# A change to a kernel

A Trainium2 kernel in Tile. Each change is traced through the code before it is run; then its result is given, and at the end why.

## The inputs

From the reference program:

~~~python
D_MODEL = 1024
BATCH = 1
SEQ = 2048
DEPTH = 1
DEC_BATCH = 8
DEC_SEQ = 16
PAST_LEN = 1024
CHUNK = 64
D_SSM = D_MODEL // 2
SSM_CH = 16
SSM_GROUPS = D_SSM // SSM_CH
SSM_STATE = 64
D_ATTN = D_MODEL - D_SSM
HEAD_DIM = 64
N_HEADS = D_ATTN // HEAD_DIM
PAST_CHUNKS = 8
BAND = PAST_CHUNKS + 1
REL_CLIP = 128
N_REL = 2 * REL_CLIP + 1
EPS = 1e-6
NEG_INF = -1e30
DT_MIN = 1e-3
DT_MAX = 1e-1
SPLITS = [D_SSM, 2 * D_SSM, 2 * D_SSM + D_ATTN, 2 * D_SSM + 2 * D_ATTN, 2 * D_SSM + 3 * D_ATTN]
D_IN = 2 * D_SSM + 4 * D_ATTN
kernel_name = "hymba_s5_chunkband_stream_step"
_drawn_inputs = setup_inputs
def setup_inputs(seed: int = 0) -> dict:
    key = jax.random.key(seed)
    ks = jax.random.split(key, 24)
    f32 = jnp.float32
    kv_rows = min(PAST_CHUNKS * CHUNK, PAST_LEN)
    nrm = lambda k, shp: jax.random.normal(k, shp, f32)
    a_im_base = math.pi * jnp.arange(SSM_STATE, dtype=f32)
    return {
        "x_prompt": nrm(ks[0], (BATCH, SEQ, D_MODEL)),
        "x_sample": nrm(ks[1], (DEC_BATCH, DEC_SEQ, D_MODEL)),
        "cache_k": nrm(ks[2], (DEPTH, DEC_BATCH, kv_rows, N_HEADS, HEAD_DIM)),
        "cache_v": nrm(ks[3], (DEPTH, DEC_BATCH, kv_rows, N_HEADS, HEAD_DIM)),
        "state_ssm_re": 0.1 * nrm(ks[4], (DEPTH, DEC_BATCH, SSM_GROUPS, SSM_STATE)),
        "state_ssm_im": 0.1 * nrm(ks[5], (DEPTH, DEC_BATCH, SSM_GROUPS, SSM_STATE)),
        "norm_gain": 1.0 + 0.05 * nrm(ks[6], (DEPTH, D_MODEL)),
        "w_in": nrm(ks[7], (DEPTH, D_MODEL, D_IN)) * D_MODEL ** -0.5,
        "ssm_a_re": -0.5 + 0.01 * nrm(ks[8], (DEPTH, SSM_GROUPS, SSM_STATE)),
        "ssm_a_im": a_im_base + 0.01 * nrm(ks[9], (DEPTH, SSM_GROUPS, SSM_STATE)),
        "ssm_b_re": nrm(ks[10], (DEPTH, SSM_GROUPS, SSM_STATE, SSM_CH)) * (2 * SSM_CH) ** -0.5,
        "ssm_b_im": nrm(ks[11], (DEPTH, SSM_GROUPS, SSM_STATE, SSM_CH)) * (2 * SSM_CH) ** -0.5,
        "ssm_c_re": nrm(ks[12], (DEPTH, SSM_GROUPS, SSM_CH, SSM_STATE)) * SSM_STATE ** -0.5,
        "ssm_c_im": nrm(ks[13], (DEPTH, SSM_GROUPS, SSM_CH, SSM_STATE)) * SSM_STATE ** -0.5,
        "ssm_d": nrm(ks[14], (DEPTH, SSM_GROUPS, SSM_CH)),
        "ssm_log_dt": jax.random.uniform(ks[15], (DEPTH, SSM_GROUPS), f32, math.log(DT_MIN), math.log(DT_MAX)),
        "w_glu": nrm(ks[16], (DEPTH, D_SSM, 2 * D_SSM)) * D_SSM ** -0.5,
        "q_norm_gain": 1.0 + 0.05 * nrm(ks[17], (DEPTH, HEAD_DIM)),
        "k_norm_gain": 1.0 + 0.05 * nrm(ks[18], (DEPTH, HEAD_DIM)),
        "rel_bias": 0.1 * nrm(ks[19], (DEPTH, N_HEADS, N_REL)),
        "w_out": nrm(ks[20], (DEPTH, D_MODEL, D_MODEL)) * D_MODEL ** -0.5,
    }
def setup_inputs(seed=0):
    import zlib
    import numpy as np
    out = dict(_drawn_inputs(seed))
    spreads = {}
    factors = {'ssm_a_re': 3.896,
     'ssm_c_re': 4.059,
     'ssm_c_im': 3.899,
     'q_norm_gain': 8.0,
     'rel_bias': 8.0}
    for name, (base, spread) in spreads.items():
        noise = np.random.default_rng([zlib.crc32(name.encode()), seed]).standard_normal(out[name].shape)
        drawn = base * np.exp(spread * noise) if base else spread * noise
        out[name] = __import__('jax').numpy.asarray(drawn.astype(out[name].dtype))
    for name, factor in factors.items():
        out[name] = (out[name] * factor).astype(out[name].dtype)
    return out
~~~

## The kernel

This version passes the check below. Parts that the changes do not touch are left out, as marked.

~~~python
import math
from contextlib import ExitStack
import concourse.bass as bass
import concourse.tile as tile
from concourse import mybir
F32 = mybir.dt.float32
F32R = mybir.dt.float32r
I32 = mybir.dt.int32
AF = mybir.ActivationFunctionType
OP = mybir.AluOpType
AX = mybir.AxisListType
PSUM = bass.MemoryType.PSUM
DRAM = bass.MemoryType.DRAM
NT = 17
TILES = [16] + list(range(16))
NG, CH, NS = 32, 16, 64
# ... lines 17 to 26 left out
def fv(ap):
    return ap.bitcast(F32)
def ap_of(t, offset, pat):
    return bass.AP(tensor=t.tensor, offset=t.offset + offset, ap=pat)
class Build:
# ... lines 32 to 35 left out
    def pool(self, st, name, bufs=1, side="left", space=None):
        kw = {"name": name, "bufs": bufs}
        if space is not None:
            kw["space"] = space
        if space is not DRAM:
            kw["side"] = side
        return st.enter_context(self.tc.tile_pool(**kw))
    def consts(self, st):
# ... lines 44 to 46 left out
        self.pst = self.pool(st, "pst", bufs=1, space=PSUM)
        d = self.pool(st, "dram", space=DRAM)
        self.u_d = d.tile([NT * 128, 512], F32, name="u_d")
        self.y_d = d.tile([NT * 128, 512], F32, name="y_d")
# ... lines 51 to 54 left out
        self.ga_d = d.tile([NT * 128, 512], F32, name="ga_d")
        self.gs_d = d.tile([NT * 128, 512], F32, name="gs_d")
        self.mt_d = d.tile([NT, 128, 8, 128], F32, name="mt_d")
# ... lines 58 to 71 left out
        self.ss = c.tile([128, NT], F32, name="ss")
        self.rstd = c.tile([128, NT], F32, name="rstd")
        self.hrstd = c.tile([128, NT], F32, name="hrstd")
# ... lines 75 to 86 left out
    def open_fg(self, st):
# ... lines 88 to 92 left out
        for ps in range(3):
            for gi in range(2):
                c = 512 * self.NAMES.index(self.PASSES[ps][gi])
                self.chunks += [((ps, gi, k), I["w_in"][128 * k:128 * k + 128, c:c + 512], k) for k in range(8)]
# ... lines 97 to 112 left out
    def conv_w(self):
# ... lines 114 to 117 left out
        raw = self.raws.pop(n)
        hi = self.wp.tile([128, 512], F32R, tag="whi", name="whi", bufs=16)
        lo = self.wp.tile([128, 512], F32R, tag="wlo", name="wlo", bufs=16)
        if k is None:
            nc.scalar.activation(out=hi, in_=raw, func=AF.Copy)
            nc.vector.tensor_sub(lo, raw, fv(hi))
        else:
            gcol = self.gain[:, k:k + 1]
            nc.scalar.activation(out=hi, in_=raw, func=AF.Copy, scale=gcol)
            nc.vector.scalar_tensor_tensor(lo, raw, gcol, fv(hi), op0=OP.mult, op1=OP.subtract)
        self.W[key] = (hi, lo)
# ... lines 129 to 131 left out
    def tick(self):
        self.step += 1
        while self.cq and self.step >= self.cq[0]:
            self.cq.pop(0)
            self.conv_w()
        while self.later and self.later[0][0] <= self.step:
            self.later.pop(0)[2]()
    def defer(self, n, fn):
        self.nd += 1
        self.later.append((self.step + n, self.nd, fn))
        self.later.sort(key=lambda e: e[:2])
# ... lines 143 to 148 left out
    def inproj(self):
# ... lines 150 to 155 left out
        seq = [(ps, t) for ps in range(3) for t in TILES]
# ... lines 157 to 161 left out
        def dma_h(i):
            if i >= len(seq):
                return
            ps, t = seq[i]
            raw = hp.tile([128, 8, 128], F32, tag="xraw", name="xraw", bufs=1)
            nc.sync.dma_start(raw, I["xT"][t])
            XR[i] = raw, load_tok(t) if ps == 0 else None
# ... lines 169 to 174 left out
        def conv_h(i):
            raw = XR[i][0]
            hi = hp.tile([128, 8, 128], F32R, tag="hhi", name="hhi")
            lo = hp.tile([128, 8, 128], F32R, tag="hlo", name="hlo")
            nc.scalar.activation(out=hi, in_=raw, func=AF.Copy)
            def rest():
                nc.vector.tensor_sub(lo, raw, fv(hi))
                xt = XR.pop(i)[1]
                if xt is not None:
                    sumsq(seq[i][1], xt)
                dma_h(i + 1)
            self.defer(2, rest)
            return hi, lo
        def rows(t):
            return slice(t * 128, (t + 1) * 128)
        def store(n, dst, src):
            self.defer(n, lambda: nc.sync.dma_start(dst, src))
        def ev_plain(g, t, z):
            r = self.rstd[:, t:t + 1]
            if g == "v" and t < 16:
                w = ev.tile([128, NH, 2, 64], F32R, tag="vhl", name="vhl", bufs=1)
                z3 = z.rearrange("p (h d) -> p h d", h=NH)
                nc.scalar.activation(out=w[:, :, 0], in_=z3, func=AF.Copy, scale=r)
                self.defer(1, lambda: nc.vector.scalar_tensor_tensor(w[:, :, 1], z3, r, fv(w[:, :, 0]), op0=OP.mult,
                                                                     op1=OP.subtract))
                store(4, self.vp_d[rows(t)], fv(w))
# ... lines 201 to 203 left out
            if g == "u":
                nc.scalar.activation(out=o, in_=z, func=AF.Copy, scale=r)
# ... lines 206 to 210 left out
                else:
                    store(3, self.vs_d, o)
                    store(3, self.O["vs"], o)
        def ev_norm(g, t, z):
            r = self.rstd[:, t:t + 1]
            zs = ev.tile([128, 512], F32, tag="zs", name="zs")
            sq = ev.tile([128, 512], F32, tag="sq", name="sq", bufs=1)
            s8 = ev.tile([128, 8], F32, tag="s8", name="s8")
            nc.scalar.activation(out=sq, in_=z, func=AF.Square, scale=r)
            nc.scalar.activation(out=zs, in_=z, func=AF.Copy, scale=r)
            z3 = zs.rearrange("p (h d) -> p h d", h=8)
            def power():
                nc.vector.tensor_reduce(s8, sq.rearrange("p (h d) -> p h d", h=8), axis=AX.X, op=OP.add)
                nc.gpsimd.tensor_scalar(s8, s8, 1.0 / 64, EPS, op0=OP.mult, op1=OP.add)
                nc.gpsimd.tensor_tensor(out=s8, in0=s8, in1=self.nhalf, op=OP.pow)
            def scale():
                nc.vector.tensor_mul(z3, z3, s8[:, :, None].to_broadcast([128, 8, 64]))
                if g == "k" and t >= 12:
                    o = ev.tile([128, 512], F32, tag="plain", name="plain")
                    nc.gpsimd.tensor_tensor(out=o.rearrange("p (h d) -> p h d", h=8), in0=z3,
                                            in1=self.kgrow[:, None, :].to_broadcast([128, 8, 64]), op=OP.mult)
                    store(4, self.O["kp"][(t - 12) * 128:(t - 11) * 128] if t < 16 else self.O["ks"], o)
            def turn():
                pt = self.pst.tile([128, 4, 128], F32, tag="tr", name="pt")
                for m in range(4):
                    nc.tensor.transpose(pt[:, m], zs[:, m * 128:(m + 1) * 128], self.ident)
                gcol = (self.kg2 if g == "k" else self.qg2)[:, 0:1]
                if t == 16:
                    o = ev.tile([128, 4, 128], F32, tag="kt", name="kt", bufs=1)
                    nc.scalar.activation(out=o, in_=pt, func=AF.Copy, scale=gcol)
                    store(2, self.ksd if g == "k" else self.qsd, o)
                    return
                hi = ev.tile([128, 4, 128], F32R, tag="kt", name="kth", bufs=1)
                lo = ev.tile([128, 4, 128], F32R, tag="ktl", name="ktl", bufs=1)
                nc.scalar.activation(out=hi, in_=pt, func=AF.Copy, scale=gcol)
                self.defer(2, lambda: nc.vector.scalar_tensor_tensor(lo, pt, gcol, fv(hi), op0=OP.mult,
                                                                     op1=OP.subtract))
                for x, o in enumerate((hi, lo)):
# ... lines 249 to 256 stand in the diff
            o = ev.tile([128, 512], F32, tag="plain", name="plain")
            h = self.hrstd[:, t:t + 1]
            nc.scalar.activation(out=th, in_=z, func=AF.Tanh, scale=h)
            nc.vector.tensor_scalar(xs, z, h, None, op0=OP.mult)
            self.defer(1, lambda: nc.vector.scalar_tensor_tensor(o, th, 1.0, xs, op0=OP.add, op1=OP.mult))
            def put():
                nc.sync.dma_start((self.ga_d if g == "ga" else self.gs_d)[rows(t)], o)
                self.flags[g, t] = True
            self.defer(4, put)
        EV = {"u": ev_plain, "v": ev_plain, "k": ev_norm, "q": ev_norm, "ga": ev_silu, "gs": ev_silu}
        x0 = ExitStack()
        p0 = self.pool(x0, "x0")
        raw = [p0.tile([128, 8, 128], F32, name=f"raw{j}") for j in range(2)]
        tok = [p0.tile([128, 1024], F32, name=f"tok{j}") for j in range(2)]
        H0 = [[hp.tile([128, 8, 128], F32R, tag=f"h{x}", name=f"h{x}") for x in ("hi", "lo")] for _ in range(2)]
        def quarter(j, q):
            c = slice(2 * q, 2 * q + 2)
            hi, lo = H0[j]
            nc.scalar.activation(out=hi[:, c], in_=raw[j][:, c], func=AF.Copy)
            nc.vector.tensor_sub(lo[:, c], raw[j][:, c], fv(hi[:, c]))
        n = 0
        for q in range(4):
            for j in range(2):
                nc.sync.dma_start(raw[j][:, 2 * q:2 * q + 2], I["xT"][TILES[j]][:, 2 * q:2 * q + 2])
                if n < self.NR:
                    self.load_w(n)
                    n += 1
        warm = self.pst.tile([128, 4, 128], F32, tag="tr", name="warm")
        for _ in range(self.WARM):
            nc.tensor.transpose(warm[:, 0], self.ident, self.ident)
        for q in range(4):
            for j in range(2):
                quarter(j, q)
                self.conv_w()
                if q == 0:
                    nc.sync.dma_start(tok[j], x3[TILES[j]])
        z0 = [self.psm.tile([128, 512], F32, tag="mm", name="z"),
              self.pst.tile([128, 4, 128], F32, tag="tr", name="z0").rearrange("p a b -> p (a b)")]
# ... lines 295 to 316 left out
        for ps in range(3):
            for ti, t in enumerate(TILES):
                if ps == 0 and ti < 2:
                    continue
                last = ti == NT - 1
                if last:
                    self.due(self.step + 4, 1.25, 16 if ps < 2 else 8)
                for gi in range(2):
                    g = passes[ps][gi]
                    z = self.psm.tile([128, 512], F32, tag="mm", name="z")
                    for k in range(8):
                        self.busy = bool(self.cq)
                        self.mm3(z, hs[0][:, k], hs[1][:, k], W[ps, gi, k], k == 0, k == 7)
                        if gi == 0 and k == 1:
                            if ps == 2 and last:
                                while not self.flags.get("y"):
                                    yield 500
                                self.glu_load(TILES[0])
                            else:
                                nxt = conv_h(ps * NT + ti + 1)
                        self.tick()
                        if ps == 2 and last and gi == 1 and k == 3:
# ... lines 339 to 343 left out
            if ps == 0:
                xst.close()
            if ps == 0:
                self.defer(2, lambda: self.flags.update(u=True))
    def exp_dve(self, pool, out, x, w):
# ... lines 349 to 358 left out
        ts(k, k, MAGIC, None, op0=OP.subtract)
# ... lines 360 to 372 left out
        stt(out, p, 1.0, fv(ki), op0=OP.add, op1=OP.mult)
        yield self.C_PREP
    def s5(self):
# ... lines 376 to 380 left out
        ps = self.pool(st, "s5ps", side="right", space=PSUM)
# ... lines 382 to 406 left out
        pst = ExitStack()
        pp = self.pool(pst, "s5p", side="right")
# ... lines 409 to 438 left out
        lh = fv(lhr)
        ll, a, ra, e, th, tl = tiny("ll"), tiny("a"), tiny("ra"), tiny("e"), tiny("th"), tiny("tl")
        tt(ll, li, lh, op=OP.subtract)
        ts(a, lh, ch, None, op0=OP.mult)
        ts(ra, a, MAGIC, MAGIC, op0=OP.add, op1=OP.subtract)
        yield self.C_PREP
        tt(a, a, ra, op=OP.subtract)
# ... lines 446 to 452 left out
        ts(th, th, MAGIC12, MAGIC12, op0=OP.add, op1=OP.subtract)
        tt(tl, a, th, op=OP.subtract)
# ... lines 455 to 458 left out
        for lo, n, base, step in ((0, 9, 0, 1), (9, 16, 8, 8), (25, 16, 0, 128)):
            nc.gpsimd.iota(NV[:, lo:lo + n], pattern=[[step, n]], base=base, channel_multiplier=0,
# ... lines 461 to 468 left out
        ts(r, f, MAGIC, MAGIC, op0=OP.add, op1=OP.subtract)
        yield 500
        tt(f, f, r, op=OP.subtract)
# ... lines 472 to 476 left out
        for out, sft in ((g, 0.0), (f, 0.25)):
# ... lines 478 to 480 left out
            ts(r, f, MAGIC, MAGIC, op0=OP.add, op1=OP.subtract)
            yield 500
            tt(r, f, r, op=OP.subtract)
# ... lines 484 to 486 left out
            nc.scalar.activation(out=out, in_=r, func=AF.Sin, scale=2.0 * math.pi)
# ... lines 488 to 508 left out
        ts(nr, ArD[:, :, 1], 1.0, None, op0=OP.subtract)
# ... lines 510 to 523 left out
        tt(fi, fi, t0, op=OP.subtract)
# ... lines 525 to 540 left out
        tt(Xs, Xs, T1, op=OP.subtract)
# ... lines 542 to 552 left out
        tt(AH0s, AH0s, T2, op=OP.subtract)
        yield 500
        pst.close()
        while not self.flags.get("u"):
# ... lines 557 to 559 left out
        for i in range(2):
            t = cp2 = mp.tile([128, GB, 128], F32, name=f"T{i}", bufs=1)
            nc.gpsimd.memset(t, 0.0)
            Tm.append(t)
# ... lines 564 to 566 left out
        def build_a(b):
# ... lines 568 to 573 left out
            tt(ca, ca, tmp, op=OP.subtract)
# ... lines 575 to 583 left out
        def build_b(b):
            gs = slice(b * GB, (b + 1) * GB)
            pv = ps.tile([128, GB, 128], F32, tag="ut", name="pv")
# ... lines 587 to 589 left out
            nc.scalar.activation(out=vb, in_=pv, func=AF.Copy)
            VB[b] = vb
        def build_c(b):
            pk = ps.tile([16, GB, 128], F32, tag="ut", name="pk")
# ... lines 594 to 602 left out
        def build_e(b):
            kr = KR.pop(b)
# ... lines 605 to 609 left out
        U, P, UT, HP = {}, {}, {}, {}
# ... lines 611 to 615 left out
        def perm_u(b, i):
            n = BLK[i][1]
            u = U.pop((b, i))
            o = mp.tile([128, GB, L, CH], F32, tag="P", name="P")
            src = u[0:n].rearrange("p j (g h) -> p g j h", g=GB)
            nc.scalar.activation(out=o[0:n], in_=src, func=AF.Copy)
            P[b, i] = o.rearrange("p g j h -> p g (j h)")
        def step_a(b, i):
# ... lines 624 to 630 left out
            p = ps.tile([128, GB, 128], F32, tag="ut", name="ut")
            o = P.pop((b, i))
            for g in range(GB):
                nc.tensor.transpose(p[:, g, 0:n], o[0:n, g], self.ident[0:n, 0:n])
            nc.scalar.activation(out=UT[b][:, :, c0:c0 + n], in_=p[:, :, 0:n], func=AF.Copy)
# ... lines 636 to 644 left out
        def tables(q):
# ... lines 646 to 655 left out
            gtt(out=co, in0=co, in1=tmp, op=OP.subtract)
# ... lines 657 to 664 left out
        def step_b1(b, g):
            v = ps.tile([128, 272], F32, tag="v", name="v", bufs=2)
            nc.tensor.matmul(v, VB[b][:, g], UT[b][:, g], start=True, stop=True)
            VV[b, g] = v
        def step_swap(b, g):
            v = VV[b, g]
            vs = mp.tile([128, 272], F32, tag="vs", name="vs")
            nc.scalar.activation(out=vs[0:64], in_=v[64:128], func=AF.Copy)
            nc.scalar.activation(out=vs[64:128], in_=v[0:64], func=AF.Copy)
            VV[b, g] = v, vs
        def step_rot(b, g):
            q = b * GB + g
            v, vs = VV.pop((b, g))
            co, si = TB.pop(q)
# ... lines 679 to 694 left out
        def step_gs(b, g):
            G, co, si = GG[b, g]
            Gs = mp.tile([128, 256], F32, tag="Gs", name="Gs", bufs=1)
            nc.scalar.activation(out=Gs[0:64], in_=G[64:128], func=AF.Copy)
            nc.scalar.activation(out=Gs[64:128], in_=G[0:64], func=AF.Copy)
            GG[b, g] = G, Gs, co, si
        def step_h(b, g):
            q = b * GB + g
            G, Gs, co, si = GG.pop((b, g))
# ... lines 704 to 707 left out
            tt(HP[b][:, g, 1:257], t3, t4, op=OP.subtract)
            nc.vector.tensor_copy(FINp[:, q:q + 1], HP[b][:, g, 256:257])
        def step_c(b, i):
            c0, n = BLK[i]
            p = ps.tile([128, GB, 128], F32, tag="y", name="y", bufs=2)
# ... lines 713 to 721 left out
        def step_y(b, i):
            c0, n = BLK[i]
            y = YS.pop((b, i))
            nc.sync.dma_start(y4[c0:c0 + n, :, b * GB * CH:(b + 1) * GB * CH], y[0:n])
        SL = self.SL_S5
# ... lines 727 to 729 left out
        for q in range(2):
            for _ in tables(q):
                yield 2 * SL
        perm_u(0, 0)
        build_b(0)
        yield SL
        for n in range(3):
            if n == 1:
                build_d(0)
            feed(n)
            if n == 0:
                build_c(0)
            if n == 2:
                build_e(0)
            yield SL
        for b in range(NBATCH):
            nx = b + 1 < NBATCH
            for sl in range(6):
                if 2 <= sl:
                    step_gs(b, sl - 2)
                if sl < 4:
                    step_b1(b, sl)
                    step_swap(b, sl)
                if 1 <= sl < 5:
                    step_rot(b, sl - 1)
                if b and 1 <= sl < 4:
                    step_y(b - 1, sl - 1)
                yield SL
                if 2 <= sl:
                    step_h(b, sl - 2)
                q = b * GB + sl
                tg = tables(q + 2) if sl < 4 and q + 2 < NG else iter(())
                next(tg, None)
                if b and sl < 3:
                    step_c(b - 1, sl)
                if nx:
                    if sl == 0:
                        build_a(b + 1)
                    if sl == 3:
                        build_b(b + 1)
                        yield SL
                    if sl == 4:
# ... lines 772 to 777 stand in the diff
                        build_e(b + 1)
                yield SL
                for _ in tg:
                    pass
        for i in range(3):
            step_c(NBATCH - 1, i)
            yield 1740
            step_y(NBATCH - 1, i)
        pf = ps.tile([32, 128], F32, tag="ut", name="pf")
        nc.tensor.transpose(pf, FINp, self.ident)
        of = mp.tile([32, 128], F32, tag="bt", name="of", bufs=1)
        nc.vector.tensor_copy(of, pf)
# ... lines 790 to 802 stand in the diff
        nc, I = self.nc, self.I
        self.st_line = ExitStack()
        c = self.pool(self.st_line, "line", side="right")
        self.rl = c.tile([NH, 768], F32, name="rl")
        self.rr = c.tile([NH, 257], F32, name="rr")
        nc.gpsimd.dma_start(self.rr, I["rel"])
    def bias_rows(self):
        nc, rl, rr = self.nc, self.rl, self.rr
        nc.vector.tensor_scalar(self.qg2, self.qg2, -0.125, None, op0=OP.mult)
        nc.vector.tensor_scalar(rl[:, 511:768], rr, -1.0, None, op0=OP.mult)
        nc.vector.tensor_scalar(rl[:, 0:511], rr[:, 0:1].to_broadcast([NH, 511]), -1.0, None, op0=OP.mult)
        nc.gpsimd.dma_start(self.rl_d, rl)
        self.st_line.close()
        yield 600
        for h in range(NH):
            nc.gpsimd.dma_start(self.tl_d[h], ap_of(self.rl_d, 768 * h, [[0, 128], [1, 767]]))
            yield 1000
    def decode(self):
        nc, I = self.nc, self.I
        st = ExitStack()
        p = self.pool(st, "dec", side="right", bufs=2)
        ps = self.pool(st, "decps", side="right", space=PSUM)
        Dn = p.tile([128, 528], F32, name="Dn", bufs=1)
        nc.sync.dma_start(Dn, ap_of(self.tl_d, 127, [[128 * 767, NH], [766, 16], [1, 528]]))
        kts = p.tile([128, 4, 128], F32, name="kts", bufs=1)
        nc.sync.dma_start(kts, self.ksd)
        qbd = p.tile([128, 4, NB, 32], F32, name="qbd", bufs=1)
        nc.gpsimd.memset(qbd, 0.0)
        for s in range(2):
            r = slice(64 * s, 64 * s + 64)
            nc.sync.dma_start(qbd[r, :, :, 16 * s:16 * s + 16].rearrange("p m b i -> p (m b) i"),
                              self.qsd[r].rearrange("p m (b i) -> p (m b) i", b=NB))
        m0 = p.tile([128, 1], F32, name="m0", bufs=1)
        m1 = p.tile([128, 1], F32, name="m1", bufs=1)
        nc.vector.tensor_reduce(m0, self.ident.rearrange("p (m s i) -> p s m i", m=4, s=2)[:, 0], axis=AX.XY, op=OP.add)
        nc.vector.tensor_scalar(m1, m0, -1.0, 1.0, op0=OP.mult, op1=OP.add)
        KV, SM, PT = {}, {}, {}
        KC = {}
# ... lines 841 to 853 left out
        def qk(b):
            kc = KC.pop(b)
            s = ps.tile([128, 2, 512], F32, tag="s", name="s")
# ... lines 857 to 866 left out
            nc.vector.tensor_tensor_reduce(out=sn.rearrange("p (a k) -> p a k", a=2), in0=s[:, :, 0:264],
                                           in1=Dn.rearrange("p (a k) -> p a k", a=2), scale=1.0, scalar=3e38,
                                           op0=OP.add, op1=OP.min, accum_out=mn[:, 0:1])
            SM[b] = sn, mn
        def soft(b):
            sn, mn = SM[b]
            pr = p.tile([128, 528], F32, tag="pr", name="pr")
            nc.scalar.activation(out=pr, in_=sn, func=AF.Exp, scale=-1.0, bias=mn[:, 0:1], accum_out=mn[:, 1:2])
            nc.vector.reciprocal(out=mn[:, 1:2], in_=mn[:, 1:2])
            nc.vector.tensor_mul(mn[:, 2:3], mn[:, 1:2], m0)
            nc.vector.tensor_mul(mn[:, 3:4], mn[:, 1:2], m1)
            SM[b] = pr, mn
        def tr(b):
            pr, mn = SM[b]
            t = ps.tile([128, 8, 128], F32, tag="pt", name="pt")
            for k in range(4):
                nc.tensor.transpose(t[:, k], pr[:, 128 * k:128 * k + 128], self.ident)
            nc.tensor.transpose(t[0:16, 4], pr[:, 512:528], self.ident)
            o = p.tile([128, 5, 128], F32, tag="pts", name="pts")
            nc.scalar.activation(out=o[:, 0:4], in_=t[:, 0:4], func=AF.Copy)
            nc.vector.tensor_copy(o[0:16, 4], t[0:16, 4])
            PT[b] = o
        def pv(b):
            vc, vn, ga = KV.pop(b)
            t = PT.pop(b)
            pr, mn = SM.pop(b)
            o = ps.tile([128, 128], F32, tag="o", name="o")
            for m in range(4):
                r = slice(32 * m, 32 * m + 32)
                c = slice(128 * m, 128 * m + 128)
                tp = (0, 32 * m)
                for k in range(4):
                    nc.tensor.matmul(o[r], t[:, k, r], vc[:, k, c], start=(k == 0), stop=False, tile_position=tp)
                nc.tensor.matmul(o[r], t[0:16, 4, r], vn[0:16, c], start=False, stop=True, tile_position=tp)
            od = p.tile([128, 64], F32, tag="od", name="od")
            nc.vector.tensor_scalar(od, o[:, 0:64], mn[:, 2:3], None, op0=OP.mult)
            nc.vector.scalar_tensor_tensor(od, o[:, 64:128], mn[:, 3:4], od, op0=OP.mult, op1=OP.add)
            nc.vector.tensor_mul(od, od, ga)
# ... lines 905 to 911 stand in the diff
                load_k(i + 2)
                yield 1100
            if 0 <= i - 1 < NB:
                soft(i - 1)
            if 0 <= i - 2 < NB:
                tr(i - 2)
                yield 550
            if 0 <= i - 3 < NB:
                pv(i - 3)
                yield 1400
            if 0 <= i - 1 < NB:
                load_v(i - 1)
        mt = p.tile([128, 512], F32, tag="mt", name="mt", bufs=1)
        nc.sync.dma_start(mt, self.ms_d)
        yield 7000
        t = ps.tile([128, 8, 128], F32, tag="pt", name="pt")
        for k in range(4):
            nc.tensor.transpose(t[:, k], mt[:, 128 * k:128 * k + 128], self.ident)
        o = p.tile([128, 5, 128], F32, tag="pts", name="pts")
        nc.scalar.activation(out=o[:, 0:4], in_=t[:, 0:4], func=AF.Copy)
        nc.sync.dma_start(self.mt_d[16, :, 4:8, :], o[:, 0:4])
        yield 430
        st.close()
    def attention(self):
        nc, I = self.nc, self.I
        st = ExitStack()
        p = self.pool(st, "att", side="right", bufs=2)
        ps = self.pool(st, "attps", side="right", space=PSUM)
        NP = 8
        sub = nc.gpsimd.tensor_tensor
        KS, Q, VB, BI, GA = {}, {}, {}, {}, {}
        S, PR, PT, SUM, OT, GT = {}, {}, {}, {}, {}, {}
        starts = [sum(self.GROUPS[:i]) for i in range(len(self.GROUPS))]
        base = [max(0, b - 2) for b in starts]
        width = max(b + n - o for b, n, o in zip(starts, self.GROUPS, base)) * 256
        grp = {P: g for g, b in enumerate(starts) for P in range(b, b + self.GROUPS[g])}
        units = [(m, P) for g, b in enumerate(starts) for m in range(4) for P in range(b, b + self.GROUPS[g])]
        jobs, need = [], []
        for m, P in units:
            g = grp[P]
            first = P == starts[g]
            for B in range(base[g] if first else P, P + 1):
                jobs.append((m, g, B, (m, P) if B == P else None))
            need.append(len(jobs))
# ... lines 956 to 961 left out
        def load(n):
# ... lines 963 to 969 left out
            for x in range(2):
                nc.sync.dma_start(fv(KS[g, m][64 * x:64 * x + 64, :, off:off + 256]), rows(self.kt_d, x))
            if u is not None:
                Q[u] = []
                for x in range(2):
                    q = p.tile([128, 2, 256], F32R, tag=f"q{x}", name=f"q{x}", bufs=3)
                    for c in range(2):
                        nc.sync.dma_start(fv(q[64 * c:64 * c + 64]), rows(self.qt_d, x))
                    Q[u].append(q)
            v = p.tile([128, 2, 2, 128], F32R, tag="vhl", name="vhl", bufs=7)
            nc.sync.dma_start(fv(v), self.vp_d[cols, 2 * m:2 * m + 2].rearrange("(t p) s x d -> p t s (x d)", p=128))
            VB[g, m, B] = v
        def load_ga(u):
            m, P = u
            ga = p.tile([128, 2, 128], F32, tag="ga", name="ga", bufs=3)
            nc.sync.dma_start(ga, self.ga_d[256 * P:256 * P + 256, 128 * m:128 * m + 128]
                              .rearrange("(t p) e -> p t e", p=128))
            GA[u] = ga
        def span(i):
            return max(0, i - 4), i + 1
        def qk(x):
            m, P, s, a = x
            i = 2 * P + a
            k0, k1 = span(i)
            n = (k1 - k0) * 128
            parts = [(0, n)] if n <= 512 else [(0, 320), (320, 320)]
            ps_s = ps.tile([128, 2, 512], F32, tag="s", name="s")
            ks = KS[grp[P], m][:, s]
            key = 128 * k0 - 256 * base[grp[P]]
            for bank, (c0, w) in enumerate(parts):
                for j, qq in enumerate(Q[m, P]):
                    nc.tensor.matmul(ps_s[:, bank, 0:w], qq[:, s, 128 * a:128 * a + 128],
                                     ks[:, key + c0:key + c0 + w], start=(j == 0), stop=(j == 1))
            sn = p.tile([128, 640], F32, tag="sn", name="sn", bufs=3)
            mn = p.tile([128, 1], F32, tag="mn", name="mn")
            b = BI[2 * m + s][:, 640 - n:640]
            if len(parts) == 2:
                o, i0, i1 = (sn.rearrange("p (a k) -> p a k", a=2), ps_s[:, :, 0:320],
                             b.rearrange("p (a k) -> p a k", a=2))
            else:
                o, i0, i1 = sn[:, 0:n], ps_s[:, 0, 0:n], b
            nc.vector.tensor_tensor_reduce(out=o, in0=i0, in1=i1, scale=1.0, scalar=3e38, op0=OP.add, op1=OP.min,
                                           accum_out=mn)
            S[x] = sn, mn, n
        def soft(x):
            m, P, s, a = x
            sn, mn, n = S.pop(x)
            if (m, P) not in SUM:
                SUM[m, P] = p.tile([128, 2, 2], F32, tag="sum", name="sum", bufs=3)
# ... lines 1019 to 1031 stand in the diff
            j = k0 - (2 * P - 4)
            n = k1 - k0
            h, l = (v[:, j:j + n, a, :] for v in PT[m, P, s])
            nc.scalar.activation(out=h, in_=t[:, 0:n], func=AF.Copy)
            post.append(lambda: nc.vector.tensor_tensor(out=l, in0=t[:, 0:n], in1=fv(h), op=OP.subtract))
        def pv(x):
            m, P, s = x
            o = ps.tile([128, 2, 128], F32, tag="o", name="o")
            w0 = 2 * P - 4
            kts = [2 * P] + [k for k in range(max(0, w0), 2 * P + 2) if k != 2 * P]
            hl = PT.pop(x)
            for n, k in enumerate(kts):
                a0, a1 = (0, 1) if k == w0 else ((1, 2) if k == 2 * P + 1 else (0, 2))
                w = VB[grp[P], m, k // 2][:, k % 2, s, :]
                for j, t in enumerate(hl):
                    nc.tensor.matmul(o[:, a0:a1], w, t[:, k - w0, a0:a1, :], start=(n == 0 and j == 0),
                                     stop=(n == len(kts) - 1 and j == 1), skip_group_check=True)
            if s == 0:
                OT[m, P] = p.tile([128, 2, 128], F32, tag="ot", name="ot")
            mine, other = ((slice(0, 64), slice(64, 128)), (slice(64, 128), slice(0, 64)))[s]
            tmp = p.tile([128, 2, 128], F32, tag="tmp", name="tmp", bufs=1)
            nc.scalar.activation(out=tmp[mine], in_=o[other], func=AF.Copy)
            ot = OT[m, P]
            post.append(lambda: nc.vector.tensor_tensor(out=ot[mine], in0=o[mine], in1=tmp[mine], op=OP.add))
        def gate_a(u):
            sm = SUM.pop(u)
            g = GA.pop(u)
            nc.vector.reciprocal(out=sm, in_=sm)
# ... lines 1060 to 1085 stand in the diff
        while nj < need[0]:
# ... lines 1087 to 1093 stand in the diff
            if i < N:
                x = subs[i]
                ui = i // 4
                m, P = units[ui]
                while not self.flags.get(("ga", 2 * P + 1)):
                    yield None
# ... lines 1100 to 1107 stand in the diff
                soft(x)
            if i >= 2 and i - 2 < N and subs[i - 2][3] == 1:
# ... lines 1110 to 1122 stand in the diff
                if lastu and r in (0, 2) and nb < len(heads):
                    bias(heads[nb])
                    nb += 1
                if r == 1 and ui + 1 < len(units):
                    load_ga(units[ui + 1])
                if ui + 1 < len(units):
# ... lines 1129 to 1134 stand in the diff
        y = self.ev.tile([128, 512], F32, tag="zs", name="y")
        self.nc.sync.dma_start(y, self.y_d[128 * t:128 * t + 128])
        self.GY[t] = y
    def glu_tr(self, t):
        nc = self.nc
        y = self.GY.pop(t)
        pt = self.pst.tile([128, 4, 128], F32, tag="tr", name="ty")
        for k in range(4):
            nc.tensor.transpose(pt[:, k], y[:, 128 * k:128 * k + 128], self.ident)
# ... lines 1144 to 1150 stand in the diff
        W, Z = self.W, {}
        def out(t):
            ms = Z.pop(t)
            pt = self.pst.tile([128, 4, 128], F32, tag="tr", name="tm")
# ... lines 1155 to 1162 stand in the diff
            if i == NT - 1:
                self.due(self.step + 2, 1.25, 8)
            if i == NT - 2:
                self.out_load(0)
            hi, lo = self.GY.pop(t)
            g = self.ev.tile([128, 512], F32, tag="plain", name="gs")
            nc.sync.dma_start(g, self.gs_d[128 * t:128 * t + 128])
            z = {}
            for f in (1, 0):
                z[f] = self.psm.tile([128, 512], F32, tag="mm", name="z")
                for k in range(4):
                    self.busy = i == NT - 1
                    self.mm3(z[f], hi[:, k], lo[:, k], W[3, f, k], k == 0, k == 3)
                    self.tick()
                    yield 650
                    if f == 1 and k == 1:
                        if i + 1 < NT:
                            self.glu_tr(TILES[i + 1])
                            yield 430
                        else:
                            self.out_conv(0)
                        if i + 2 < NT:
                            self.glu_load(TILES[i + 2])
                    if f == 0 and k == 1 and i:
                        out(TILES[i - 1])
                        yield 430
                if f == 1:
                    th = self.ev.tile([128, 512], F32, tag="sq", name="th", bufs=1)
# ... lines 1191 to 1198 stand in the diff
        m = self.hp.tile([128, 8, 128], F32, tag="xraw", name="mt", bufs=1)
        self.nc.sync.dma_start(m, self.mt_d[TILES[i]])
        self.OM[i] = m
    def out_conv(self, i):
        m = self.OM.pop(i)
# ... lines 1204 to 1210 stand in the diff
        x3 = I["x"].rearrange("(t p) d -> t p d", p=128)
        M, H = self.OM, self.OH
        load, conv = self.out_load, self.out_conv
        def ready(i):
            return i < NT and (TILES[i] == 16 or ("att", TILES[i] // 2) in self.flags)
        def ahead(i):
            if i + 1 not in H and i + 1 in M:
                conv(i + 1)
                def more():
                    if ready(i + 2):
                        load(i + 2)
                self.defer(3, more)
            elif i + 1 not in H and ready(i + 1):
                load(i + 1)
        for i, t in enumerate(TILES):
            while i not in H:
                if i in M:
                    conv(i)
                    while self.later:
                        self.later.pop(0)[2]()
                elif ready(i):
                    load(i)
                else:
                    yield 500
            hi, lo = H.pop(i)
            for f in range(2):
                c = slice(512 * f, 512 * f + 512)
                x = self.ev.tile([128, 512], F32, tag="zs", name="x")
                nc.sync.dma_start(x, x3[t][:, c])
                z = self.psm.tile([128, 512], F32, tag="mm", name="z")
                for k in range(8):
                    self.busy = bool(self.cq)
                    self.mm3(z, hi[:, k], lo[:, k], self.W[4, f, k], k == 0, k == 7)
                    self.tick()
                    if k in (1, 5):
                        ahead(i)
                    yield 650
                o = self.ev.tile([128, 512], F32, tag="plain", name="o")
                nc.vector.tensor_tensor(out=o, in0=z, in1=x, op=OP.add)
                dst = O["yp"][128 * t:128 * t + 128, c] if t < 16 else O["ys"][:, c]
                nc.sync.dma_start(dst, o)
    R_PREP, R_S5, R_DEC = 0.2, 0.42, 0.9
# ... lines 1253 to 1258 stand in the diff
    def background(self):
        yield 3000
        yield from self.bias_rows()
        yield from self.s5()
        while not self.flags.get(("ga", 16)):
            yield None
        yield from self.decode()
        self.flags["dec"] = True
        yield from self.attention()
    def foreground(self):
        yield from self.inproj()
        yield from self.glu()
        yield from self.outproj()
    def ratio(self):
        if self.busy:
            return 0.0
        if not self.flags.get("u"):
            return self.R_PREP
        if not self.flags.get("y"):
            return self.R_S5
        if not self.flags.get("dec"):
            return self.R_DEC
        left = 1224 - 16 * 2 * self.GROUPS[-1] - self.MARGIN - self.step
        return min(2.0, max(0.5, self.att_left * 2.625 * self.SL_ATT / (650.0 * max(left, 1))))
    busy = False
    def run(self):
        with ExitStack() as st:
            self.GY, self.OM, self.OH = {}, {}, {}
            self.consts(st)
            self.open_fg(st)
            self.late_consts()
            bg = self.background()
            alive = True
            credit = 0.0
            for cst in self.foreground():
                credit += cst * self.ratio()
                while alive and credit > 0:
                    try:
# ... lines 1297 to 1300 left out
                    if w is None:
# ... lines 1302 to 1306 left out
def layout(inp):
# ... lines 1308 to 1318 left out
    a = {
        "x": x,
        "xT": x.reshape(NT, 128, 8, 128).transpose(0, 3, 2, 1),
# ... lines 1322 to 1336 left out
OUTS = {
    "yp": (2048, 1024), "ys": (128, 1024),
    "kp": (512, 512), "vp": (512, 512), "rp": (32, 64), "ip": (32, 64),
    "ks": (128, 512), "vs": (128, 512), "rs": (256, 64), "is": (256, 64),
# ... lines 1341 to 1358 left out
~~~

## The check

Each version is built for the chip and then run in the instruction-level simulator with its race detector on. The run must end, and the outputs must be finite and agree with the reference within bounds. A version can fail by a data race, a semaphore race, a deadlock, NaN or inf, wrong values, a read of memory that it has not written, or a refusal by the build. The simulator fills memory that was never written with NaN and refuses most reads of bytes that still belong to an earlier tile. Tile gives a tile its slot at its first write; tiles of one tag take their slots in the order in which the code first writes them, while other ready work may be reordered; a deadlock over slots is found when the kernel is built.

## Change 1, to the kernel above

~~~diff
--- before.py
+++ after.py
@@ -249,8 +249,8 @@
                     dst = (self.kt_d if g == "k" else self.qt_d)[x].rearrange("(m p) t -> p m t", p=128)
                     store(2 + 3 * x, dst[:, :, t * 128:(t + 1) * 128], fv(o))
             self.defer(2, power)
-            self.defer(7, scale)
-            self.defer(11, turn)
+            self.defer(self.T_SCALE, scale)
+            self.defer(self.T_TURN, turn)
         def ev_silu(g, t, z):
             th = ev.tile([128, 512], F32, tag="zs", name="th")
             xs = ev.tile([128, 512], F32, tag="sq", name="xs", bufs=1)
@@ -772,6 +772,7 @@
                         build_c(b + 1)
                         yield SL
                         build_d(b + 1)
+                        yield SL
                     if sl >= 3:
                         feed(3 * (b + 1) + sl - 3)
                     if sl == 5:
@@ -790,13 +791,14 @@
         nc.sync.dma_start(self.O["rp"], of[:, 0:64])
         nc.sync.dma_start(self.O["ip"], of[:, 64:128])
         for i in range(2):
+            yield 1500
             pf = ps.tile([128, 128], F32, tag="ut", name="pf2")
             nc.tensor.transpose(pf, FINs[:, 4 * i:4 * i + 4].rearrange("p b g -> p (b g)"), self.ident)
             of = mp.tile([128, 128], F32, tag="bt", name="of2", bufs=1)
             nc.vector.tensor_copy(of, pf)
             nc.sync.dma_start(self.O["rs"][128 * i:128 * i + 128], of[:, 0:64])
             nc.sync.dma_start(self.O["is"][128 * i:128 * i + 128], of[:, 64:128])
-        yield 300
+        yield 1500
         self.flags["y"] = True
         st.close()
     def bias_line(self):
@@ -905,7 +907,7 @@
             nc.sync.dma_start(ap_of(self.ms_d, 16 * b * 512, [[64, NH], [512, 16], [1, 64]]), od)
         load_k(0)
         load_k(1)
-        yield 9000
+        yield 12000
         for i in range(NB + 3):
             if i < NB:
                 qk(i)
@@ -1019,13 +1021,15 @@
             nc.scalar.activation(out=sn[:, 0:n], in_=sn[:, 0:n], func=AF.Exp, scale=-1.0, bias=mn,
                                  accum_out=SUM[m, P][:, a, s:s + 1])
             PR[x] = sn
-        def tr(x):
+        def tr(x, gate):
             m, P, s, a = x
             k0, k1 = span(2 * P + a)
             pr = PR.pop(x)
             t = ps.tile([128, 8, 128], F32, tag="pt", name="pt")
             for k in range(k1 - k0):
                 nc.tensor.transpose(t[:, k], pr[:, 128 * k:128 * k + 128], self.ident)
+            if gate is not None:
+                gate_b(gate, t[:, 6:8])
             if a == 0:
                 PT[m, P, s] = (p.tile([128, 6, 2, 128], F32R, tag="pth", name="pth"),
                                p.tile([128, 6, 2, 128], F32R, tag="ptl", name="ptl"))
@@ -1060,26 +1064,30 @@
             g4 = g.rearrange("p t (s d) -> p t s d", s=2)
             nc.gpsimd.tensor_tensor(out=g4, in0=g4, in1=sm[:, :, :, None].to_broadcast([128, 2, 2, 64]), op=OP.mult)
             GT[u] = g
-        def gate_b(u):
+        def gate_b(u, t):
             m, P = u
             g = GT.pop(u)
-            t = self.pst.tile([128, 2, 128], F32, tag="tr", name="tg")
             for a in range(2):
                 nc.tensor.transpose(t[:, a], g[:, a], self.ident)
             o = p.tile([128, 2, 128], F32, tag="mo", name="mo")
-            nc.vector.tensor_mul(o, OT.pop(u), t)
+            ot = OT.pop(u)
             def put():
                 nc.sync.dma_start(self.mt_d[2 * P:2 * P + 2, :, 4 + m, :].rearrange("t p q -> p t q"), o)
                 if m == 3:
                     self.flags["att", P] = True
-            post.append(put)
+            def mul():
+                nc.vector.tensor_mul(o, ot, t)
+                late.append(put)
+            post.append(mul)
         subs = [(m, P, s, a) for m, P in units for s in range(2) for a in range(2)]
         SL = self.SL_ATT
         heads = [2 * m + s for g in range(len(starts)) for m in range(4) for s in range(2)]
         bias(heads[0])
         bias(heads[1])
-        post = []
+        post, late = [], []
         def flush():
+            while late:
+                late.pop(0)()
             while post:
                 post.pop(0)()
         nb, nj = 2, 0
@@ -1087,7 +1095,7 @@
             load(nj)
             nj += 1
         load_ga(units[0])
-        yield 12 * SL
+        yield 16 * SL
         N = len(subs)
         for i in range(N + 8):
             self.att_left = N + 8 - i
@@ -1100,8 +1108,10 @@
                 qk(x)
                 yield SL
                 flush()
+            gate = units[(i - 7) // 4] if i >= 7 and (i - 7) % 4 == 0 and (i - 7) // 4 < len(units) else None
             if 0 <= i - 1 < N:
-                tr(subs[i - 1])
+                tr(subs[i - 1], gate)
+                gate = None
                 yield SL
                 flush()
             if i < N:
@@ -1110,13 +1120,12 @@
                 pv(subs[i - 2][:3])
                 yield SL
                 flush()
+            if gate is not None:
+                gate_b(gate, ps.tile([128, 8, 128], F32, tag="pt", name="pt")[:, 6:8])
+                yield SL
+                flush()
             if i >= 4 and (i - 4) % 4 == 0 and (i - 4) // 4 < len(units):
                 gate_a(units[(i - 4) // 4])
-            if i >= 7 and (i - 7) % 4 == 0 and (i - 7) // 4 < len(units):
-                u = units[(i - 7) // 4]
-                gate_b(u)
-                yield SL // 2
-                flush()
             if i < N:
                 r = i % 4
                 lastu = P == starts[grp[P]] + self.GROUPS[grp[P]] - 1
@@ -1129,6 +1138,7 @@
                     while nj < need[ui + 1] and need[ui + 1] - nj > 1 - r:
                         load(nj)
                         nj += 1
+        flush()
         self.flags["att"] = True
         st.close()
     def glu_load(self, t):
@@ -1144,7 +1154,7 @@
         hi = self.hp.tile([128, 8, 128], F32R, tag="hhi", name="yh")
         lo = self.hp.tile([128, 8, 128], F32R, tag="hlo", name="yl")
         nc.scalar.activation(out=hi[:, 0:4], in_=pt, func=AF.Copy)
-        nc.vector.tensor_tensor(out=lo[:, 0:4], in0=pt, in1=fv(hi[:, 0:4]), op=OP.subtract)
+        self.defer(1, lambda: nc.vector.tensor_tensor(out=lo[:, 0:4], in0=pt, in1=fv(hi[:, 0:4]), op=OP.subtract))
         self.GY[t] = hi, lo
     def glu(self):
         nc = self.nc
@@ -1155,8 +1165,8 @@
             for k in range(4):
                 nc.tensor.transpose(pt[:, k], ms[:, 128 * k:128 * k + 128], self.ident)
             o = self.ev.tile([128, 4, 128], F32, tag="kt", name="mo", bufs=1)
-            nc.scalar.activation(out=o, in_=pt, func=AF.Copy)
-            nc.sync.dma_start(self.mt_d[t, :, 0:4, :], o)
+            nc.scalar.activation(out=o, in_=pt, func=AF.Copy, scale=0.5)
+            self.defer(2, lambda: nc.sync.dma_start(self.mt_d[t, :, 0:4, :], o))
         for i, t in enumerate(TILES):
             if i == 0:
                 self.due(self.step + 16, 10, 8)
@@ -1191,8 +1201,10 @@
                     nc.scalar.activation(out=th, in_=z[1], func=AF.Tanh, scale=0.5)
             ms = self.ev.tile([128, 512], F32, tag="ktl", name="ms", bufs=1)
             nc.vector.scalar_tensor_tensor(ms, th, 1.0, z[0], op0=OP.add, op1=OP.mult)
-            nc.vector.scalar_tensor_tensor(ms, ms, 0.5, g, op0=OP.mult, op1=OP.mult)
             Z[t] = ms
+            if i + 1 < NT:
+                self.defer(1, lambda ms=ms, g=g: nc.gpsimd.tensor_tensor(out=ms, in0=ms, in1=g, op=OP.mult))
+        nc.vector.tensor_tensor(out=ms, in0=ms, in1=g, op=OP.mult)
         yield 500
         out(TILES[-1])
     def out_load(self, i):
@@ -1204,7 +1216,7 @@
         hi = self.hp.tile([128, 8, 128], F32R, tag="hhi", name="mh")
         lo = self.hp.tile([128, 8, 128], F32R, tag="hlo", name="ml")
         self.nc.scalar.activation(out=hi, in_=m, func=AF.Copy)
-        self.defer(2, lambda: self.nc.vector.tensor_sub(lo, m, fv(hi)))
+        self.defer(2, lambda: self.nc.gpsimd.tensor_tensor(out=lo, in0=m, in1=fv(hi), op=OP.subtract))
         self.OH[i] = hi, lo
     def outproj(self):
         nc, I, O = self.nc, self.I, self.O
@@ -1253,6 +1265,7 @@
     MARGIN = 4
     att_left = 136
     C_PREP = 400
+    T_SCALE, T_TURN = 8, 14
     WARM = 24
     SL_S5, SL_ATT = 800, 660
     GROUPS = [4, 2, 2]
~~~

### Trace

1. The diff in order.
- ev_norm: `scale` moves from 7 to 8 ticks and `turn` from 11 to 14. Tags zs, s8, plain, kt, ktl and PSUM tr.
- s5: one more `yield SL` after `build_d(b + 1)`, and longer yields around the final transposes (PSUM ut, tag bt).
- decode: 9000 becomes 12000.
- attention: `gate_b` writes `t[:, 6:8]` of the "pt" tile instead of a "tr" tile. Its multiply and store are postponed through `post` and `late`.
- glu_tr: the low half is deferred by 1. glu: the 0.5 moves into `out`, the product with `g` goes to GpSimd, and the store is deferred by 2.
- out_conv: the subtraction goes to GpSimd.
- Constants `T_SCALE, T_TURN = 8, 14`.

2. Does the later `turn` collide with tiles of the same tags? Take a norm evicted at step s.
- `power` is at s+2, `scale` at s+8, `turn` at s+14, `lo` at s+16, and the stores at s+16 and s+19.
- The next group is evicted at s+8 and the one after at s+16. With two slots, zs has its last read traced at s+14, before the third first write. The next s8 writes are at s+10 and s+18, after the read at s+8.
- kt and ktl have one slot each. The next turn is at s+22, after s+19. The tr tile is read until s+16, also before s+22.
- When `scale` and the next eviction share step s+8, the tick runs inside the k loop, before the eviction.

Within the passes the numbers hold, given two zs slots. The ev pool's default count is left out.

3. What happens at the hand-over to glu, where a tile takes 8 steps? `glu_tr` runs at step 2 of a tile, its deferred `lo` at step 3, `out` at step 6, and `ms` (tag ktl) is written after step 8.
- If q were the second group of the last pass, `turn` would land at glu step 14, in the same k as `out(TILES[0])`. Its `lo` would need ktl from `ms`, which `out` still reads, while `out` needs tr. That would be a cycle.
- If q were the first group, `turn` lands at step 6 of tile 0, where `if f == 0 and k == 1 and i` skips `out`, and `lo` at step 8 precedes `ms`. No cycle appears.
- If the last pass holds the two gates, nothing arises.

PASSES is left out. Both decode and attention wait on `("ga", ...)`, which fits ga being produced last. The cycle needs one unseen ordering and is not shown by printed lines.

4. Does slower s5 stall inproj? The last tile calls `self.due(self.step + 4, 1.25, 16 if ps < 2 else 8)`, so `self.busy = bool(self.cq)` may be true and `ratio` 0.0. Then `while not self.flags.get("y"): yield 500` would never end unless y was set already. So the budget matters.
- After u, about 528 steps lie before the last tile: 528 x 650 x 0.42 is about 144000, less some 7000 for busy steps.
- With eight batches of four groups, s5's loop is 7 x 15 + 12 = 117 slots of 800, about 93600 (110 slots before). Start-up is about 10000, the tail 5220, and the final yields 4500. The total is near 113000.

The sum stays under about 137000, provided preparation ends in pass 0. The unseen prep yields keep a small doubt.

5. Does decode finish before `out_load(0)` reads mt_d[16] at i = 15? A glu tile costs 8 x 650 + 860 = 6060, so 15 tiles at 0.9 give about 82000. Decode needs 12000 + 8 x 3050 + 7430, about 44000. The store is traced first, with room.

Attention prefetches kt_d one unit ahead. It begins some 70 steps after y, and early units read only early tiles, whose stores come 19 steps after eviction. That read is after its write.

6. Does the gate fit in the "pt" tile? It is [128, 8, 128] fp32, two banks, with indices 4 to 7 in the second. `span` gives at most five chunks, indices 0 to 4, so 6 and 7 are free.
- Index 4 and indices 6, 7 share a bank. The PSUM page of the Trainium skill says a first-flag write clears bits and not data, and a transpose never needs to accumulate here. Index 4 survives.
- ACT reads 0:n while DVE reads 6:8, both possibly in bank 1. Two engines on one bank would collide, but accesses within one tile by two engines are serialized.

The multiply has one PSUM input, `t`, and SBUF `ot`; all three shapes are [128, 2, 128].

7. Trips of the gate.
- i = 7: gate is unit 0, inside `tr(subs[6])`. `gate_a` ran at i = 4, so GT exists. `pv` for s = 1 ran at i = 5 and its addition was flushed, so OT is complete. After the yield, `flush` runs mul, then the low-half subtraction, before any new pt tile. OT of unit 1 is first written later, in `pv` at i = 7.
- i = 67: unit 15, the same order.
- Last, with N = 128: i = 127 takes unit 30 in `tr(subs[126])`, and i = 131 takes unit 31. There i - 1 = 130 is past N, so gate stays set and the standalone block allocates a pt tile.

`gate = None` after `tr` stops a second pop.

8. Is the last store lost? `flush` empties `late` first, then `post`; mul appends `put` during the latter. At i = 131 the flush runs mul and leaves `put`. No later flush occurs in the loop, since qk, tr and pv are over. The added `flush()` after the loop runs it, sets `("att", 7)`, and comes before `st.close()`. Each flag is set after its DMA is traced, so outproj's load follows the store.

9. Is glu's arithmetic preserved? Before: (th + 1) * z0 * 0.5 * g. Now (th + 1) * z0, then * g, then `scale=0.5` at the copy. Equal.
- The deferred product of tile i runs at step 1 of tile i + 1, and `out` reads it at step 6. The lambda binds `ms=ms, g=g`.
- The next `g` load is traced before that read, which two plain slots cover; even one would only wait, since the product does not depend on the new load.
- For i = 16 nothing is deferred; the DVE product stands after the loop, before `out(TILES[-1])`.
- GpSimd's operands are `ms` and `g`, both SBUF.

The store of the last tile is traced two ticks into outproj, long before mt_d[15] is loaded. The kt slot is reused 8 steps later, or 2 steps later by `out(TILES[-1])`, each time after the store at +2.

10. Remaining moves.
- `glu_tr`'s `lo` is written at step 3, before the next tile's first matmul. The inproj call is in omitted lines near k == 3 of the last group, with ticks left.
- `out_conv` called at k = 5 has its `lo` traced at k = 7, before the next tile; the reload of xraw comes at defer 3, after that read. Inputs `m` and `hi` are in SBUF, legal for GpSimd; the F32R output matches what DVE wrote. Whether the builder objects to GpSimd there, the Trainium skill does not say.

11. Weighing. No certain fault was met. The remaining doubts are the pass order behind step 3, the schedule margin of step 4 and the F32R output on GpSimd. The riskiest new access is the gate in `t[:, 6:8]` beside live transposes; `k0, k1 = span(2 * P + a)` with at most five chunks closes it, and the trailing `flush()` closes the last store. The forecast is a pass.

Verdict before the run: it passes the check (chance of passing: 82 in 100).

### Result

The version passed the check.

## Why change 1 passed

A near version read memory that it had not written, or went out of bounds:

~~~text
RuntimeError: Attempt to read data for sbuf tensor mo_7682 (id: 1412) accessed memory that's potentially conflicting with
  - mt_7249 (line 926, 
~~~

From that version to this one:

~~~diff
--- before.py
+++ after.py
@@ -1029,4 +1029,6 @@
             for k in range(k1 - k0):
                 nc.tensor.transpose(t[:, k], pr[:, 128 * k:128 * k + 128], self.ident)
+            if gate is not None:
+                gate_b(gate, t[:, 6:8])
             if a == 0:
                 PT[m, P, s] = (p.tile([128, 6, 2, 128], F32R, tag="pth", name="pth"),
@@ -1037,6 +1039,4 @@
             nc.scalar.activation(out=h, in_=t[:, 0:n], func=AF.Copy)
             post.append(lambda: nc.vector.tensor_tensor(out=l, in0=t[:, 0:n], in1=fv(h), op=OP.subtract))
-            if gate is not None:
-                gate_b(gate, t[:, 6:8])
         def pv(x):
             m, P, s = x
@@ -1076,6 +1076,8 @@
                 if m == 3:
                     self.flags["att", P] = True
-            post.append(lambda: nc.vector.tensor_mul(o, ot, t))
-            late.append(put)
+            def mul():
+                nc.vector.tensor_mul(o, ot, t)
+                late.append(put)
+            post.append(mul)
         subs = [(m, P, s, a) for m, P in units for s in range(2) for a in range(2)]
         SL = self.SL_ATT
@@ -1137,5 +1139,4 @@
                         load(nj)
                         nj += 1
-        yield SL
         flush()
         self.flags["att"] = True
@@ -1201,6 +1202,8 @@
             ms = self.ev.tile([128, 512], F32, tag="ktl", name="ms", bufs=1)
             nc.vector.scalar_tensor_tensor(ms, th, 1.0, z[0], op0=OP.add, op1=OP.mult)
-            self.defer(1, lambda ms=ms, g=g: nc.gpsimd.tensor_tensor(out=ms, in0=ms, in1=g, op=OP.mult))
             Z[t] = ms
+            if i + 1 < NT:
+                self.defer(1, lambda ms=ms, g=g: nc.gpsimd.tensor_tensor(out=ms, in0=ms, in1=g, op=OP.mult))
+        nc.vector.tensor_tensor(out=ms, in0=ms, in1=g, op=OP.mult)
         yield 500
         out(TILES[-1])
~~~

The easiest place to break was the gate's store. `flush` empties `late` before `post`, so anything put into `late` together with its producer in `post` is emitted first. Here `mul` does the multiply and only then runs `late.append(put)`. The store therefore waits for the next `flush`, after `o` has been written. The bare `flush()` after the loop emits unit 31's store before `st.close()`.

The near version had `post.append(lambda: nc.vector.tensor_mul(o, ot, t))` followed at once by `late.append(put)`. Its next flush traced the DMA out of `o` before anything had written `o`. The deciding rule is the checker's: it refuses most reads of a tile before its first write, such as this DMA's, when its bytes can still be an earlier tile's. The order follows from the code.

The message fits. It names a read of `mo` against an `mt`. Counting from the hunk headers, its line 926 is decode's `mt = p.tile([128, 512], F32, tag="mt", ...)`, in a right-side pool closed before attention opens its own. The reader is thus likely attention's `mo`, not the `mo` in glu's `out`. Unit 0 at i = 7 would be the first occasion; the message does not print the unit.

The trace in hindsight. The forecast was right. Step 8 decided it: "`flush` empties `late` first, then `post`; mul appends `put` during the latter", with the trailing `flush()` closing unit 31. The near version had the trailing `flush()` too; what it lacked was the append of `put` inside `mul`. Step 7's trips recount correctly: 32 units, N = 128, units 0, 15, 30 and 31 at i = 7, 67, 127 and 131.



Step 11 ranked `t[:, 6:8]` as the riskiest access, though the near failure was the store order that step 8 closed. Steps 2, 3 and 4 rested on left-out lines: pool counts, PASSES and the preparation yields. The pass settles, for this build, that no slot cycle or stall arose and that the F32R output on GpSimd was accepted. It settles nothing about the chip.

To carry over. When a change splits a write and the store that reads it into two deferred lists, check which list is drained first and that the store is queued only once the write has been emitted; then check that a final drain emits the last store before the pool closes.
